# Order of the value preparation for sparse attention, relative to the retention and attention loops, for both 512-key halves

A Trainium2 kernel in Tile, reviewed for correctness before it was run.

## The reference

~~~python
import jax
import jax.numpy as jnp
from jax import lax
import numpy as np
D_MODEL = 1024
BATCH = 1
SEQ = 1024
DEPTH = 1
CHUNK = 64
Q_BLOCK = 128
PLE_DIM = 256
EPS = 1e-6
ROPE_THETA = 500000.0
RET_HEADS = 8
RET_DK = 64
RET_DV = 64
RET_THETA = 10000.0
RET_W = RET_HEADS * RET_DV
DSA_HEADS = 8
DSA_HEAD_DIM = 64
DSA_ROPE = DSA_HEAD_DIM // 4
DSA_NOPE = DSA_HEAD_DIM - DSA_ROPE
DSA_LATENT = 128
DSA_VDIM = 64
DSA_W = DSA_HEADS * DSA_VDIM
TOPK_MAX = 256
IDX_HEADS = 8
IDX_DIM = 32
IDX_ROPE = IDX_DIM // 4
MIX_W = RET_W + DSA_W
IN_SPLITS = (RET_HEADS * RET_DK, RET_HEADS * RET_DK, RET_W, RET_W,
             DSA_HEADS * DSA_HEAD_DIM, DSA_LATENT, DSA_ROPE, DSA_W,
             IDX_HEADS * IDX_DIM, IDX_DIM, IDX_HEADS)
IN_WIDTH = sum(IN_SPLITS)
kernel_name = "hybrid_retention_dsa_block"
def rms_norm(x, g):
    xf = x.astype(jnp.float32)
    y = xf * lax.rsqrt(jnp.mean(xf * xf, -1, keepdims=True) + EPS)
    return (y * g.astype(jnp.float32)).astype(x.dtype)
def head_group_norm(o, g):
    of = o.astype(jnp.float32)
    mu = jnp.mean(of, -1, keepdims=True)
    var = jnp.mean(jnp.square(of - mu), -1, keepdims=True)
    y = ((of - mu) * lax.rsqrt(var + EPS)).reshape(o.shape[:-2] + (-1,))
    return (y * g.astype(jnp.float32)).astype(o.dtype)
def rotary(x, pos, theta):
    r = x.shape[-1]
    inv = theta ** (-jnp.arange(0, r, 2, dtype=jnp.float32) / r)
    ang = pos.astype(jnp.float32)[:, None] * inv[None, :]
    shape = (ang.shape[0],) + (1,) * (x.ndim - 3) + (r // 2,)
    cos = jnp.cos(ang).reshape(shape)
    sin = jnp.sin(ang).reshape(shape)
    xf = x.astype(jnp.float32)
    x1, x2 = xf[..., : r // 2], xf[..., r // 2:]
    out = jnp.concatenate([x1 * cos - x2 * sin, x2 * cos + x1 * sin], -1)
    return out.astype(x.dtype)
def partial_rotary(x, pos, n_rot, theta):
    return jnp.concatenate([rotary(x[..., :n_rot], pos, theta), x[..., n_rot:]], -1)
def retention(q, k, v):
    B, S, H, dk = q.shape
    dv = v.shape[-1]
    nC = S // CHUNK
    dt = q.dtype
    log_g = jnp.log1p(-jnp.exp2(-5.0 - jnp.arange(H, dtype=jnp.float32)))
    n = jnp.arange(CHUNK, dtype=jnp.float32)
    intra = jnp.exp(log_g[:, None, None] * jnp.abs(n[:, None] - n[None, :]))
    zeta = jnp.exp(log_g[:, None] * (CHUNK - 1 - n)[None, :])
    xi = jnp.exp(log_g[:, None] * (n + 1.0)[None, :])
    chunk_decay = jnp.exp(log_g * CHUNK)[:, None, None]
    qc = q.reshape(B, nC, CHUNK, H, dk) * (dk ** -0.5)
    kc = k.reshape(B, nC, CHUNK, H, dk)
    vc = v.reshape(B, nC, CHUNK, H, dv)
    scores = jnp.einsum('bcnhd,bcmhd->bchnm', qc, kc) * intra.astype(dt)
    o_intra = jnp.einsum('bchnm,bcmhe->bcnhe', scores, vc)
    kv = jnp.einsum('bcmhd,bcmhe,hm->cbhde', kc, vc, zeta.astype(dt)).astype(jnp.float32)
    def step(state, kv_c):
        return chunk_decay * state + kv_c, state
    _, prev = lax.scan(step, jnp.zeros((B, H, dk, dv), jnp.float32), kv)
    o_cross = jnp.einsum('bcnhd,cbhde,hn->bcnhe', qc, prev.astype(dt), xi.astype(dt))
    return (o_intra + o_cross).reshape(B, S, H, dv)
def sparse_attention(q_nope, q_pe, c_kv, k_pe, q_idx, k_idx, w_idx, w_uk, w_uv):
    B, S = c_kv.shape[:2]
    n_sel = min(TOPK_MAX, S // 4)
    n_blk = S // Q_BLOCK
    q_lat = jnp.einsum('bshn,hnc->bshc', q_nope, w_uk)
    key_chunk = jnp.arange(S) // CHUNK
    scale = DSA_HEAD_DIM ** -0.5
    idx_scale = IDX_DIM ** -0.5
    gather = jax.vmap(lambda table, ids: table[ids])
    def to_blocks(a):
        return jnp.moveaxis(a.reshape((B, n_blk, Q_BLOCK) + a.shape[2:]), 1, 0)
    def block(args):
        blk, ql, qp, qi, wi = args
        t = blk * Q_BLOCK + jnp.arange(Q_BLOCK)
        valid = key_chunk[None, :] <= (t // CHUNK)[:, None]
        rel = jax.nn.relu(jnp.einsum('bthd,bsd->bths', qi, k_idx) * idx_scale)
        score = jnp.einsum('bth,bths->bts', wi, rel).astype(jnp.float32)
        score = jnp.where(valid[None], score, -jnp.inf)
        top_val, top_idx = lax.top_k(score, n_sel)
        sel_ok = jnp.isfinite(top_val)
        c_sel = gather(c_kv, top_idx)
        pe_sel = gather(k_pe, top_idx)
        logits = (jnp.einsum('bthc,btkc->bthk', ql, c_sel)
                  + jnp.einsum('bthr,btkr->bthk', qp, pe_sel)).astype(jnp.float32) * scale
        logits = jnp.where(sel_ok[:, :, None, :], logits, -jnp.inf)
        prob = jax.nn.softmax(logits, axis=-1).astype(c_kv.dtype)
        o_lat = jnp.einsum('bthk,btkc->bthc', prob, c_sel)
        return jnp.einsum('bthc,hcd->bthd', o_lat, w_uv)
    out = lax.map(block, (jnp.arange(n_blk), to_blocks(q_lat), to_blocks(q_pe),
                          to_blocks(q_idx), to_blocks(w_idx)))
    return jnp.moveaxis(out, 0, 1).reshape(B, S, DSA_HEADS, DSA_VDIM)
def setup_inputs(seed: int = 0) -> dict:
    key = jax.random.key(seed)
    ks = jax.random.split(key, 13)
    f32 = jnp.float32
    def normal(k, shape, scale):
        return jax.random.normal(k, shape, f32) * scale
    def gain(k, shape):
        return 1.0 + 0.01 * jax.random.normal(k, shape, f32)
    return {
        "x": normal(ks[0], (BATCH, SEQ, D_MODEL), 1.0),
        "p": normal(ks[1], (DEPTH, BATCH, SEQ, PLE_DIM), 1.0),
        "positions": jnp.arange(SEQ, dtype=jnp.int32),
        "norm_mix": gain(ks[2], (DEPTH, D_MODEL)),
        "w_in": normal(ks[3], (DEPTH, D_MODEL, IN_WIDTH), D_MODEL ** -0.5),
        "ret_norm": gain(ks[4], (DEPTH, RET_W)),
        "kv_norm": gain(ks[5], (DEPTH, DSA_LATENT)),
        "w_uk": normal(ks[6], (DEPTH, DSA_HEADS, DSA_NOPE, DSA_LATENT), DSA_NOPE ** -0.5),
        "w_uv": normal(ks[7], (DEPTH, DSA_HEADS, DSA_LATENT, DSA_VDIM), DSA_LATENT ** -0.5),
        "w_out": normal(ks[8], (DEPTH, MIX_W, D_MODEL), MIX_W ** -0.5),
        "norm_ple": gain(ks[9], (DEPTH, D_MODEL)),
        "w_ple_gate": normal(ks[10], (DEPTH, D_MODEL, D_MODEL), D_MODEL ** -0.5),
        "w_ple_proj": normal(ks[11], (DEPTH, PLE_DIM, D_MODEL), PLE_DIM ** -0.5),
        "norm_final": gain(ks[12], (D_MODEL,)),
    }
def reference(x, p, positions, norm_mix, w_in, ret_norm, kv_norm, w_uk, w_uv, w_out,
              norm_ple, w_ple_gate, w_ple_proj, norm_final):
    B, S, _ = x.shape
    split_at = np.cumsum(IN_SPLITS)[:-1].tolist()
    for i in range(DEPTH):
        h = rms_norm(x, norm_mix[i])
        proj = h @ w_in[i]
        (r_q, r_k, r_v, r_g, d_q, d_c, d_pe, d_g,
         i_q, i_k, i_w) = jnp.split(proj, split_at, axis=-1)
        r_q = rotary(r_q.reshape(B, S, RET_HEADS, RET_DK), positions, RET_THETA)
        r_k = rotary(r_k.reshape(B, S, RET_HEADS, RET_DK), positions, RET_THETA)
        r_v = r_v.reshape(B, S, RET_HEADS, RET_DV)
        ret = head_group_norm(retention(r_q, r_k, r_v), ret_norm[i]) * jax.nn.silu(r_g)
        d_q = d_q.reshape(B, S, DSA_HEADS, DSA_HEAD_DIM)
        q_pe = rotary(d_q[..., :DSA_ROPE], positions, ROPE_THETA)
        q_nope = d_q[..., DSA_ROPE:]
        c_kv = rms_norm(d_c, kv_norm[i])
        k_pe = rotary(d_pe, positions, ROPE_THETA)
        q_idx = partial_rotary(i_q.reshape(B, S, IDX_HEADS, IDX_DIM), positions, IDX_ROPE, ROPE_THETA)
        k_idx = partial_rotary(i_k, positions, IDX_ROPE, ROPE_THETA)
        w_idx = i_w * (IDX_HEADS ** -0.5)
        dsa = sparse_attention(q_nope, q_pe, c_kv, k_pe, q_idx, k_idx, w_idx,
                               w_uk[i], w_uv[i]).reshape(B, S, DSA_W) * jax.nn.silu(d_g)
        x = x + jnp.concatenate([ret, dsa], axis=-1) @ w_out[i]
        gate = jax.nn.sigmoid(rms_norm(x, norm_ple[i]) @ w_ple_gate[i])
        x = x + gate * (p[i] @ w_ple_proj[i])
    return rms_norm(x, norm_final)
_first_inputs = setup_inputs
def setup_inputs(seed=0):
    import zlib
    import numpy as np
    out = dict(_first_inputs(seed))
    spreads = {}
    factors = {}
    for name, (base, spread) in spreads.items():
        noise = np.random.default_rng([zlib.crc32(name.encode()), seed]).standard_normal(out[name].shape)
        drawn = base * np.exp(spread * noise) if base else spread * noise
        out[name] = jnp.asarray(drawn.astype(out[name].dtype))
    for name, factor in factors.items():
        out[name] = (out[name] * factor).astype(out[name].dtype)
    return out
_narrow_inputs = setup_inputs
def setup_inputs(seed=0):
    out = dict(_narrow_inputs(seed))
    wider = {'norm_mix': 6.57, 'ret_norm': 12.0, 'kv_norm': 12.0, 'norm_ple': 12.0, 'norm_final': 6.5}
    for name, times in wider.items():
        mean = out[name].mean()
        out[name] = (mean + times * (out[name] - mean)).astype(out[name].dtype)
    return out
_drawn_inputs = setup_inputs
def setup_inputs(seed=0):
    import zlib
    import numpy as np
    out = dict(_drawn_inputs(seed))
    spreads = {}
    factors = {'kv_norm': 3.049, 'norm_ple': 2.753}
    for name, (base, spread) in spreads.items():
        noise = np.random.default_rng([zlib.crc32(name.encode()), seed]).standard_normal(out[name].shape)
        drawn = base * np.exp(spread * noise) if base else spread * noise
        out[name] = jnp.asarray(drawn.astype(out[name].dtype))
    for name, factor in factors.items():
        out[name] = (out[name] * factor).astype(out[name].dtype)
    return out
~~~

## The kernel before

This version read memory that it had not written, or went out of bounds:

~~~text
RuntimeError: Attempt to read data for sbuf tensor vd0_3999 (id: 748) accessed memory that's potentially conflicting with
  - ql_2696 (line 189, 
~~~

Parts that the change does not touch are left out, as marked.

~~~python
import math
from contextlib import ExitStack
import numpy as np
import concourse.bass as bass
import concourse.tile as tile
from concourse import mybir
F32 = mybir.dt.float32
FR = mybir.dt.float32r
BF = mybir.dt.bfloat16
I32 = mybir.dt.int32
U16 = mybir.dt.uint16
AF = mybir.ActivationFunctionType
OP = mybir.AluOpType
AX = mybir.AxisListType
PSUM = bass.MemoryType.PSUM
DRAM = bass.MemoryType.DRAM
S = 1024
D = 1024
NT = 8
EPS = 1e-6
MAGIC = 12582912.0
def _cody():
# ... lines 23 to 27 left out
CODY = _cody()
PI_LO = float(np.nextafter(np.float32(math.pi), np.float32(0)))
O_RQ, O_RK, O_RV, O_RG, O_DQ, O_DC, O_DPE, O_DG, O_IQ, O_IK, O_IW = (
    0, 512, 1024, 1536, 2048, 2560, 2688, 2704, 3216, 3472, 3504)
GAM = [1.0 - 2.0 ** (-5 - h) for h in range(8)]
CI = 0
CV = CI + 128
CG = CV + 16
CM = CG + 512
CN = CM + 1024
WK = 9
TI = list(range(2, NT))
N6 = len(TI)
OFF = [64 * i * (i + 1) for i in range(NT + 1)]
NSC = OFF[NT]
def consts():
# ... lines 44 to 61 left out
    x[0:64] = np.tile(inv_pe, 8)
    x[64:96] = np.tile(inv_ix, 8)
# ... lines 64 to 127 left out
def _body(ctx, nc, tc, ap, dbg):
    V, A, G, T, Y = nc.vector, nc.scalar, nc.gpsimd, nc.tensor, nc.sync
    def f(t):
        return t.bitcast(F32)
    def pool(name, **kw):
        return tc.tile_pool(name=name, bufs=kw.pop("bufs", 1), reuse_waits="tile", **kw)
# ... lines 134 to 139 left out
    dram = ctx.enter_context(tc.tile_pool(name="dram", bufs=1, space=DRAM))
# ... lines 141 to 143 left out
    cst = cpool.tile([128, CG], F32, name="cst")
    vecs = cpool.tile([128, 17], F32, name="vecs")
    rstd = cpool.tile([128, NT], F32, name="rstd")
    wi = mpool.tile([128, NT, 8], F32, name="wi")
    bias = mpool.tile([128, NSC], BF, name="bias")
    ones1 = cpool.tile([128, 1], F32, name="ones1")
    mhalf = cpool.tile([128, 16], F32, name="mhalf")
# ... lines 151 to 153 left out
    d_x = dram.tile([2, 128, 2, S], F32, name="d_x")
    d_i = dram.tile([2, 256, S], F32, name="d_i")
    d_q = dram.tile([2, 384, S], F32, name="d_q")
    d_r = [dram.tile([2, 128, 2, S], F32, name=f"d_r{g}") for g in range(4)]
    d_n = [dram.tile([4, 128, 2, 256], F32, name=f"d_n{c}") for c in range(6)]
    d_mix = dram.tile([NT, 128, 512], F32, name="d_mix")
    d_xa = dram.tile([NT, 128, 1024], F32, name="d_xa")
    d_xb = dram.tile([NT, 128, 1024], F32, name="d_xb")
    ps = ctx.enter_context(ExitStack())
    psA = ps.enter_context(pool("psA", space=PSUM))
    def big():
        return psA.tile([128, S], F32, name="big", bufs=2)
    def nb():
        return psA.tile([128, 512], F32, name="nb", bufs=4)
# ... lines 168 to 170 left out
    xhi = [xpool.tile([128, S], FR, name=f"xhi{k}") for k in range(NT)]
    xlo = [xpool.tile([128, S], FR, name=f"xlo{k}") for k in range(NT)]
    def load_w(src, b):
        n = 512 // b * b
        raw = wpool.tile([128, 512], F32, name="wraw", bufs=4)[:, :n].rearrange("p (a b) -> p a b", b=b)
        Y.dma_start(raw, src)
        hi = wpool.tile([128, 512], FR, name="whi", bufs=6)[:, :n].rearrange("p (a b) -> p a b", b=b)
        lo = wpool.tile([128, 512], FR, name="wlo", bufs=6)[:, :n].rearrange("p (a b) -> p a b", b=b)
# ... lines 179 to 183 left out
    rstd_b = rpool.tile([128, S], F32, name="rstd_b")
    cg_t = rpool.tile([128, 512], F32, name="cg_t")
    wk_ = rt.enter_context(pool("work", bufs=WK))
    nsp = rt.enter_context(pool("gates", bufs=3))
    def wk(name, dt=F32):
        return wk_.tile([128, 1024], dt, name=name, tag="wk")
# ... lines 190 to 197 left out
    acc = p1p.tile([128, S], F32, name="acc")
    def load_x(k):
        raw = p1p.tile([128, S], F32, name="xraw", bufs=4)
# ... lines 201 to 210 left out
    posi = p1p.tile([128, S], I32, name="posi")
# ... lines 212 to 219 left out
    PI = [[nb(), nb()]]
# ... lines 221 to 239 left out
    def rsqrt(out, ssum, n, w):
        a = tiny.tile([128, 16], F32, name="rs_a")[:, :w]
        y = tiny.tile([128, 16], F32, name="rs_y")[:, :w]
        z = tiny.tile([128, 16], F32, name="rs_z")[:, :w]
# ... lines 244 to 249 left out
    cosr = rpool.tile([128, S], F32, name="cosr")
    sinr = rpool.tile([128, S], F32, name="sinr")
# ... lines 252 to 330 left out
    SL = {i: slice(OFF[i], OFF[i + 1]) for i in range(NT)}
    tk = ctx.enter_context(ExitStack())
    sc = tk.enter_context(pool("scores")).tile([128, NSC - OFF[2]], F32, name="sc")
    ix = ctx.enter_context(ExitStack())
    ixp = ix.enter_context(pool("idx"))
    ks = ixp.tile([96, S], FR, name="ks")
# ... lines 337 to 340 left out
    for i in TI:
        w = 128 * (i + 1)
        qs = ixp.tile([96, 8, 128], FR, name="qs", bufs=2)
# ... lines 344 to 365 left out
    def n_chunk(c, func):
        ws = [load_w(ap["w_n"][c, kg], 256) for kg in range(4)]
        for tg in range(2):
            for a in range(4):
                j = 4 * tg + a
                if a % 2 == 0:
                    pb = nb().rearrange("p (a b) -> p a b", b=256)
                    st = nsp.tile([128, 2, 256], F32, name="nst")
# ... lines 374 to 384 left out
    d_c = dram.tile([2, 128, S], F32, name="d_c")
# ... lines 386 to 395 left out
    rkv = cpool.tile([128, NT], F32, name="rkv")
# ... lines 397 to 431 left out
    tb = tkp.tile([128, NSC - OFF[2]], BF, name="tb")
    tl = tb.bitcast(U16)
    KS = {i: slice(OFF[i] - OFF[2], OFF[i + 1] - OFF[2]) for i in TI}
# ... lines 435 to 437 left out
    def small(name, dt=F32, bufs=2):
        return tkp.tile([128, N6], dt, name=name, bufs=bufs)
    def count(src, thr, op):
        cnt = small("cnt")
        for n, i in enumerate(TI):
            junk = tkp.tile([128, S], BF, name="junk", bufs=2)
# ... lines 444 to 470 left out
    for n, i in enumerate(TI):
        r = tkp.tile([128, S], F32, name="res")[:, :128 * (i + 1)]
# ... lines 473 to 496 left out
    for n, i in enumerate(TI):
        w = 128 * (i + 1)
        cum = tkp.tile([128, S], F32, name="res")[:, :w]
        eq = tkp.tile([128, S], BF, name="junk", bufs=2)[:, :w]
# ... lines 501 to 516 left out
    def bank(name, bufs=1):
        return psC.tile([128, 512], F32, name=name, bufs=bufs)
# ... lines 519 to 521 left out
    cm_t = rk_.tile([128, 1024], F32, name="cm_t")
    retn_b = rk_.tile([128, 512], F32, name="retn_b")
# ... lines 524 to 526 left out
    def retention(g, hf):
        ts = slice(512 * hf, 512 * hf + 512)
        qst = [rp_.tile([128, 512], FR, name=f"qst{h}") for h in range(2)]
        kst = [rp_.tile([128, 512], FR, name=f"kst{h}") for h in range(2)]
        kl = rp_.tile([128, 512], FR, name="kl")
        def row(hl, r0):
            return d_r[g][hl, r0:r0 + 32, :, ts].rearrange("r x t -> (r x) t")
        vr = rp_.tile([128, 4, 128], F32, name="vr")
        gt = rp_.tile([128, 4, 128], F32, name="gt")
# ... lines 536 to 546 left out
        vt = rp_.tile([128, 4, 2, 2, 64], FR, name="vt")
# ... lines 548 to 552 left out
        kn = rp_.tile([128, 4, 2, 128], FR, name="kn")
# ... lines 554 to 562 left out
        if hf == 0:
            states[g] = rp_.tile([128, NT, 64], F32, name="st")
# ... lines 565 to 570 left out
            T.matmul(o, kn[:, c, 0], vt[:, c, :, 1], start=False, stop=False)
            T.matmul(o, kn[:, c, 1], vt[:, c, :, 0], start=False, stop=True)
            for h in range(2):
                r = slice(64 * h, 64 * h + 64)
                s1 = 4 * hf + c + 1
                if s1 == 1:
                    V.tensor_copy(st[r, 1], o[r, h])
                else:
                    V.scalar_tensor_tensor(st[r, s1], st[r, s1 - 1], gcol[r], o[r, h], op0=OP.mult, op1=OP.add)
        sx = [rp_.tile([128, 2, 4, 64], FR, name=f"sx{h}") for h in range(2)]
        cs = slice(1, 4) if hf == 0 else slice(0, 4)
        ss = slice(1, 4) if hf == 0 else slice(4, 8)
        for h in range(2):
            r = slice(64 * h, 64 * h + 64)
            o = slice(64 - 64 * h, 128 - 64 * h)
            x = sx[h]
            A.activation(x[r, 0, cs], st[r, ss], AF.Copy, scale=gcol[r])
            V.scalar_tensor_tensor(x[r, 1, cs], st[r, ss], gcol[r], f(x)[r, 0, cs], op0=OP.mult, op1=OP.subtract)
            Y.dma_start(f(x)[o, :, cs], f(x)[r, :, cs])
        og = rp_.tile([128, 4, 2, 64], F32, name="og")
        mk = cm_t[:, 256 * g:256 * g + 256].rearrange("p (h t) -> p h t", h=2)
        sh, sl_ = [], []
        for h in range(2):
            r = slice(64 * h, 64 * h + 64)
            pm = bank("ra" if h == 0 else "rb").rearrange("p (c t) -> p c t", c=4)
            for c in range(4):
                tsl = slice(128 * c, 128 * c + 128)
                T.matmul(pm[:, c], kst[h][:, tsl], qst[h][:, tsl], start=True, stop=False)
                T.matmul(pm[:, c], kl[r, tsl], qst[h][r, tsl], start=False, stop=True)
            sm = rp_.tile([128, 4, 128], F32, name="sm")
            sh.append(rp_.tile([128, 4, 128], FR, name=f"sh{h}", bufs=1))
            sl_.append(rp_.tile([128, 4, 128], FR, name=f"sl{h}", bufs=1))
            V.tensor_tensor(out=sm, in0=pm, in1=mk[:, h:h + 1].to_broadcast([128, 4, 128]), op=OP.mult)
            A.activation(sh[h], sm, AF.Copy)
            G.tensor_tensor(out=sl_[h], in0=sm, in1=f(sh[h]), op=OP.subtract)
        for c2 in range(2):
            po = bank("ra" if c2 == 0 else "rb").rearrange("p (c h l d) -> p c h l d", c=2, h=2, l=2)
            for cc in range(2):
                c = 2 * c2 + cc
                tsl = slice(128 * c, 128 * c + 128)
                for h in range(2):
                    o = po[:, cc, h]
                    T.matmul(o, sh[h][:, c], vt[:, c, h], start=True, stop=False)
                    if hf or c:
                        T.matmul(o, qst[h][:, tsl], sx[h][:, :, c], start=False, stop=False)
                    T.matmul(o[:, 0], sl_[h][:, c], vt[:, c, h, 0], start=False, stop=True)
            V.tensor_reduce(og[:, 2 * c2:2 * c2 + 2].rearrange("p c h d -> p (c h) d"),
                            po.rearrange("p c h l d -> p (c h) d l"), AX.X, OP.add)
        o3 = og.rearrange("p c h d -> p (c h) d")
        su = tiny.tile([128, 8], F32, name="su")
        V.tensor_reduce(su, o3, AX.X, OP.add)
        V.tensor_scalar(su, su, -1.0 / 64.0, None, op0=OP.mult)
        G.tensor_tensor(out=o3, in0=o3, in1=su[:, :, None].to_broadcast([128, 8, 64]), op=OP.add)
        sq = rp_.tile([128, 8, 64], F32, name="sq", tag="vr")
        A.activation(sq, o3, AF.Square)
        vs = tiny.tile([128, 8], F32, name="vs")
        V.tensor_reduce(vs, sq, AX.X, OP.add)
        rv = tiny.tile([128, 8], F32, name="rv")
        rsqrt(rv, vs, 64, 8)
        V.tensor_tensor(out=o3, in0=o3, in1=rv[:, :, None].to_broadcast([128, 8, 64]), op=OP.mult)
        G.tensor_tensor(out=gt, in0=og.rearrange("p c h d -> p c (h d)"), in1=gt, op=OP.mult)
        Y.dma_start(d_mix[4 * hf:4 * hf + 4, :, 128 * g:128 * g + 128].rearrange("j p c -> p j c"), gt)
    da = ctx.enter_context(ExitStack())
    dkA = da.enter_context(pool("dsak0"))
    dw_ = da.enter_context(pool("dsaw", bufs=2))
    dp = ctx.enter_context(ExitStack())
    dp_ = dp.enter_context(pool("dsap"))
    ckh = dp_.tile([128, S], FR, name="ckh")
    ckl = dp_.tile([128, S], FR, name="ckl")
    Y.dma_start(f(ckh), d_c[0])
    Y.dma_start(f(ckl), d_c[1])
    def small_w(src, n, name):
        raw = dw_.tile([128, S], F32, name="wsr", tag="lm", bufs=4)[:, :n]
        hi = dp_.tile([128, n], FR, name=name + "h")
        lo = dp_.tile([128, n], FR, name=name + "l")
        Y.dma_start(raw, src)
        A.activation(hi, raw, AF.Copy)
        G.tensor_tensor(out=lo, in0=raw, in1=f(hi), op=OP.subtract)
        return hi, lo
    ukh, ukl = small_w(ap["w_uk"].rearrange("c h n -> c (h n)"), 1024, "uk")
    uvh, uvl = small_w(ap["w_uv"], 512, "uv")
    def lg_tile():
        return bank("lg", 3)
    PARTS = []
    def new_part(pool_, n):
        kk = pool_.tile([128, 8, 512], FR, name=f"kk{n}")
        kl = pool_.tile([128, 4, 512], FR, name=f"kl{n}")
        vd = pool_.tile([128, 4, 8, 2, 64], FR, name=f"vd{n}")
        PARTS.append((kk, kl, vd))
    def prep_v(j):
        vd = PARTS[j // 4][2][:, j % 4]
        pv = lg_tile()
        tsl = slice(128 * j, 128 * j + 128)
        T.matmul(pv, ckh[:, tsl], uvh, start=True, stop=False)
        T.matmul(pv, ckh[:, tsl], uvl, start=False, stop=False)
        T.matmul(pv, ckl[:, tsl], uvh, start=False, stop=True)
        pv4 = pv.rearrange("p (a d) -> p a d", d=64)
        A.activation(vd[:, :, 0], pv4, AF.Copy)
        V.tensor_tensor(out=vd[:, :, 1], in0=pv4, in1=f(vd)[:, :, 0], op=OP.subtract)
    def prep_k(n, h):
        kk, kl = PARTS[n][0][:, h], PARTS[n][1][:, h // 2]
        r = slice(64 * (h % 2), 64 * (h % 2) + 64)
        sl = slice(512 * n, 512 * n + 512)
        w = slice(128 * h, 128 * h + 128)
        pk = lg_tile()
        T.matmul(pk, ukh[:, w], ckh[:, sl], start=True, stop=False)
        T.matmul(pk, ukh[:, w], ckl[:, sl], start=False, stop=False)
        T.matmul(pk, ukl[:, w], ckh[:, sl], start=False, stop=True)
        A.activation(kk, pk, AF.Copy)
        V.tensor_tensor(out=kl[r], in0=pk[r], in1=f(kk)[r], op=OP.subtract)
        for p0, t, hl in ((0, kk, 0), (64, kk, 0), (r.start, kl, 1)):
            Y.dma_start(f(t)[p0:p0 + 16], d_x[hl, 104:112, :, sl].rearrange("j x t -> (j x) t"))
    blocks = {}
    def start_block(i):
        tsl = slice(256 * i, 256 * i + 256)
        q = []
        for hh in range(2):
            t = dw_.tile([128, 2, 2, 256], FR, name="qd", bufs=3)
            q.append(t)
            for n in range(2):
                for par in range(2):
                    p0 = 64 * (n ^ par)
                    Y.dma_start(f(t)[p0:p0 + 16, :, par], d_x[n, 32 * hh:32 * hh + 32, :, tsl].rearrange(
                        "(h two j) x t -> two (j x) h t", two=2, j=8)[par])
                    Y.dma_start(f(t)[p0 + 16:p0 + 64, :, par], d_q[n, 192 * hh:192 * hh + 192, tsl].rearrange(
                        "(h two j) t -> two j h t", two=2, j=48)[par])
        gd = dw_.tile([128, 2, 512], F32, name="gd", bufs=1)
        for c in range(2):
            Y.dma_start(gd[:, :, 256 * c:256 * c + 256], d_n[4 + c][i])
        od = dw_.tile([128, 2, 8, 64], F32, name="od", bufs=2)
        den = tiny.tile([128, 2, 8], F32, name="den")
        blocks[i] = q, gd, od, den
    def attend(i, h):
        q, gd, od, den = blocks[i]
        q = q[h // 4][:, h // 2 % 2, h % 2]
        r = slice(64 * (h % 2), 64 * (h % 2) + 64)
        mxv = tiny.tile([128, 4], F32, name="mxv")
        pt = []
        for a in range(2):
            j = 2 * i + a
            w = 128 * (j + 1)
            tsl = slice(128 * a, 128 * a + 128)
            lm = dw_.tile([128, S], F32, name="lm", bufs=4)
            mx = mxv[:, a:a + 1]
            part = mxv[:, 2 + a:3 + a]
            for n, c0 in enumerate(range(0, w, 512)):
                c1 = min(w, c0 + 512)
                kk, kl = PARTS[n][0][:, h], PARTS[n][1][:, h // 2]
                lg = lg_tile()[:, :c1 - c0]
                T.matmul(lg, q[:, tsl], kk[:, :c1 - c0], start=True, stop=False)
                T.matmul(lg, q[r, tsl], kl[r, :c1 - c0], start=False, stop=True)
                V.tensor_tensor_reduce(out=lm[:, c0:c1], in0=lg, in1=bias[:, OFF[j] + c0:OFF[j] + c1], scale=1.0,
                                       scalar=-3.0e38 if c0 == 0 else part, op0=OP.add, op1=OP.max,
                                       accum_out=part if c1 < w else mx)
            V.tensor_scalar(mx, mx, -0.125, None, op0=OP.mult)
            A.activation(lm[:, :w], lm[:, :w], AF.Exp, bias=mx, scale=0.125, accum_out=den[:, a, h:h + 1])
            pt.append(lm)
        ot = bank("oo")[:, :256]
        n_s = 2 * i + 2
        for s0 in range(0, n_s, 2):
            last = s0 == 2 * i
            tp = bank("tp", 2)
            cols = []
            o = 0
            for s in (s0, s0 + 1):
                ks_ = slice(128 * s, 128 * s + 128)
                c0 = o
                for a in range(2):
                    if last and s == s0 + 1 and a == 0:
                        continue
                    T.transpose(tp[:, o:o + 128], pt[a][:, ks_], ident)
                    o += 128
                cols.append((s, c0, o))
            th = dw_.tile([128, 512], FR, name="th")
            tl_ = dw_.tile([128, 512], FR, name="tl")
            A.activation(th[:, :o], tp[:, :o], AF.Copy)
            V.tensor_tensor(out=tl_[:, :o], in0=tp[:, :o], in1=f(th)[:, :o], op=OP.subtract)
            for s, c0, c1 in cols:
                q0 = 256 - (c1 - c0)
                v2 = PARTS[s // 4][2][:, s % 4, h].rearrange("p l d -> p (l d)")
                end = s == n_s - 1
                T.matmul(ot[:, q0:], v2, th[:, c0:c1], start=s == 0, stop=False, skip_group_check=end)
                T.matmul(ot[:, q0:], v2, tl_[:, c0:c1], start=False, stop=s >= n_s - 2, skip_group_check=end)
        os_ = dw_.tile([128, 256], F32, name="os")
        A.activation(os_, ot, AF.Copy)
        tbp = bank("oo").rearrange("p (j d) -> p j d", d=128)
        for a in range(2):
            T.transpose(tbp[:, a], os_[:, 128 * a:128 * a + 128], ident)
        V.tensor_reduce(od[:, :, h], tbp[:, 0:2].rearrange("p j (l d) -> p j d l", l=2), AX.X, OP.add)
    def end_block(i):
        q, gd, od, den = blocks[i]
        rd = tiny.tile([128, 2, 8], F32, name="rd")
        V.reciprocal(rd, den)
        G.tensor_tensor(out=od, in0=od, in1=rd[:, :, :, None].to_broadcast([128, 2, 8, 64]), op=OP.mult)
        o2 = od.rearrange("p a h d -> p a (h d)")
        G.tensor_tensor(out=o2, in0=o2, in1=gd, op=OP.mult)
        return o2
    new_part(dkA, 0)
    start_block(0)
    start_block(1)
    for n in range(8):
        retention(n // 2, n % 2)
        if n < 4:
            prep_v(n)
        prep_k(0, n)
        attend(0, n)
    mixed = {0: end_block(0)}
    for h in range(8):
        attend(1, h)
    mixed[1] = end_block(1)
    rp.close()
    wo_s = ctx.enter_context(ExitStack())
    wo_ = wo_s.enter_context(pool("wo", side="right", bufs=4))
    ow_ = wo_s.enter_context(pool("outw", side="right", bufs=2))
    dkB = da.enter_context(ExitStack())
    dkB_ = dkB.enter_context(pool("dsak1", side="right"))
    new_part(dkB_, 1)
    def prep_wo(k):
        raw = ow_.tile([128, 1024], F32, name="twr")
        Y.dma_start(raw, ap["w_out"][k])
        hi = wo_.tile([128, 1024], FR, name="woh")
        lo = wo_.tile([128, 1024], FR, name="wol")
        A.activation(hi, raw, AF.Copy)
        G.tensor_tensor(out=lo, in0=raw, in1=f(hi), op=OP.subtract)
        return hi, lo
    def project(src, ws, base, dst):
        pt = bank("ra")
        for k in range(4):
            T.transpose(pt[:, 128 * k:128 * k + 128], src[:, 128 * k:128 * k + 128], ident)
        hi = ow_.tile([128, 512], FR, name="mTh", bufs=1)
        lo = ow_.tile([128, 512], FR, name="mTl", bufs=1)
        A.activation(hi, pt, AF.Copy)
        V.tensor_tensor(out=lo, in0=pt, in1=f(hi), op=OP.subtract)
        xt = ow_.tile([128, D], F32, name="xt", tag="twr")
        Y.dma_start(xt, base)
        for nh in range(2):
            sl = slice(512 * nh, 512 * nh + 512)
            po = bank("rb")
            for k in range(4):
                ks_ = slice(128 * k, 128 * k + 128)
                wh, wl = ws[k]
                T.matmul(po, hi[:, ks_], wh[:, sl], start=k == 0, stop=False)
                T.matmul(po, hi[:, ks_], wl[:, sl], start=False, stop=False)
                T.matmul(po, lo[:, ks_], wh[:, sl], start=False, stop=k == 3)
            V.tensor_tensor(out=xt[:, sl], in0=po, in1=xt[:, sl], op=OP.add)
        Y.dma_start(dst, xt)
    start_block(2)
    wr = [prep_wo(k) for k in range(4)]
    for n in range(8):
        if n < 4:
            prep_v(4 + n)
        prep_k(1, n)
        attend(2, n)
        mr = ow_.tile([128, 512], F32, name="mr", bufs=1)
        Y.dma_start(mr, d_mix[n])
        project(mr, wr, ap["x"][128 * n:128 * n + 128, :], d_xa[n])
    dp.close()
    mixed[2] = end_block(2)
    start_block(3)
    wd = [prep_wo(4 + k) for k in range(4)]
    for h in range(8):
        attend(3, h)
        if h > 1:
            project(mixed[(h - 2) // 2][:, h % 2], wd, d_xa[h - 2], d_xb[h - 2])
    mixed[3] = end_block(3)
    for j in (6, 7):
        project(mixed[3][:, j % 2], wd, d_xa[j], d_xb[j])
    dkB.close()
    da.close()
    wo_s.close()
    ps.close()
    mid.close()
    psD = ps.enter_context(pool("psD", space=PSUM))
    tl2 = ctx.enter_context(ExitStack())
    wt_ = tl2.enter_context(pool("tailw"))
    tw_ = tl2.enter_context(pool("tail", bufs=2))
    nf_b = wt_.tile([128, D], F32, name="nf_b")
    G.dma_start(nf_b, rows_to_all(ap["norm_final"], D))
    def prep_w(src, name, col=None):
        raw = tw_.tile([128, 1024], F32, name="twr", bufs=4)
        Y.dma_start(raw, src)
        hi = wt_.tile([128, 1024], FR, name=name + "h")
        lo = wt_.tile([128, 1024], FR, name=name + "l")
        if col is None:
            A.activation(hi, raw, AF.Copy)
            G.tensor_tensor(out=lo, in0=raw, in1=f(hi), op=OP.subtract)
        else:
            A.activation(hi, raw, AF.Copy, scale=col)
            V.scalar_tensor_tensor(lo, raw, col, f(hi), op0=OP.mult, op1=OP.subtract)
        return hi, lo
    wp = [prep_w(ap["w_ple"][k], f"wp{k}") for k in range(2)]
    wg = [prep_w(ap["w_gate"][k], f"wg{k}", vecs[:, 8 + k:9 + k]) for k in range(8)]
    def transposed(src, name):
        hi = tw_.tile([128, 8, 128], FR, name=name + "h", tag="tTh")
        lo = tw_.tile([128, 8, 128], FR, name=name + "l", tag="tTl")
        pt = psD.tile([128, 8, 128], F32, name="pt", tag="pp", bufs=4)
        for k in range(8):
            T.transpose(pt[:, k], src[:, 128 * k:128 * k + 128], ident)
        A.activation(hi, pt, AF.Copy)
        V.tensor_tensor(out=lo, in0=pt, in1=f(hi), op=OP.subtract)
        return hi, lo
    def gemm(hi, lo, ws, name):
        po = psD.tile([128, 1024], F32, name=name, tag="pp", bufs=4)
        n = len(ws)
        for k in range(n):
            wh, wl = ws[k]
            for m, (a, b) in enumerate(((hi[k], wh), (hi[k], wl), (lo[k], wh))):
                for nh in range(2):
                    sl = slice(512 * nh, 512 * nh + 512)
                    T.matmul(po[:, sl], a, b[:, sl], start=k == 0 and m == 0, stop=k == n - 1 and m == 2)
        return po
    for j in range(NT):
        xt = tw_.tile([128, D], F32, name="xt", bufs=4)
        Y.dma_start(xt, d_xb[j])
        sq = tw_.tile([128, D], F32, name="sqx")
        s1 = tiny.tile([128, 1], F32, name="s1")
        A.activation(sq, xt, AF.Square, accum_out=s1)
        r1 = tiny.tile([128, 1], F32, name="r1")
        rsqrt(r1, s1, D, 1)
        V.tensor_scalar(r1, r1, 0.5, None, op0=OP.mult)
        pr = tw_.tile([128, 2, 128], F32, name="pr")
        Y.dma_start(pr, ap["pT"][:, 128 * j:128 * j + 128].rearrange("(k p) t -> p k t", p=128))
        ph = tw_.tile([128, 2, 128], FR, name="ph")
        pl = tw_.tile([128, 2, 128], FR, name="pl")
        A.activation(ph, pr, AF.Copy)
        G.tensor_tensor(out=pl, in0=pr, in1=f(ph), op=OP.subtract)
        hi, lo = transposed(xt, "xT")
        pp = gemm([ph[:, k] for k in range(2)], [pl[:, k] for k in range(2)], wp, "ple")
        pg = gemm([hi[:, k] for k in range(8)], [lo[:, k] for k in range(8)], wg, "pg")
        A.activation(sq, pg, AF.Tanh, scale=r1)
        V.scalar_tensor_tensor(sq, sq, 1.0, pp, op0=OP.add, op1=OP.mult)
        V.scalar_tensor_tensor(xt, sq, 0.5, xt, op0=OP.mult, op1=OP.add)
        A.activation(sq, xt, AF.Square, accum_out=s1)
        rsqrt(r1, s1, D, 1)
        V.scalar_tensor_tensor(xt, xt, r1, nf_b, op0=OP.mult, op1=OP.mult)
        Y.dma_start(ap["out"][128 * j:128 * j + 128, :], xt)
def kernel(**inputs):
    import concourse.bacc as bacc
    from concourse.bass_utils import run_bass_kernel_spmd
    arrays = layout(**inputs)
    nc = bacc.Bacc("TRN2", target_bir_lowering=False, num_devices=1)
    ap = {}
    for name, a in arrays.items():
        ap[name] = nc.dram_tensor("in_" + name, a.shape, mybir.dt.from_np(a.dtype), kind="ExternalInput").ap()
    ap["out"] = nc.dram_tensor("out", (S, D), F32, kind="ExternalOutput").ap()
    with tile.TileContext(nc, schedule_with_timeline_sim=True) as tc:
        body(nc, tc, ap)
    r = run_bass_kernel_spmd(nc, [{"in_" + k: v for k, v in arrays.items()}], core_ids=[0])
    return r.results[0]["out"].reshape(1, S, D)
~~~

## The change

The kernel interleaves retention, key preparation and per-head attention so that the engines overlap. The value tiles `vd0` and `vd1` hold every head of a 128-key block at once, while keys are prepared head by head. The change builds all four value blocks of a half before the first `attend` that uses that half. Key preparation stays interleaved head by head, just ahead of its use.

~~~diff
--- before.py
+++ after.py
@@ -767,12 +767,12 @@
         return o2
     new_part(dkA, 0)
     start_block(0)
     start_block(1)
+    for j in range(4):
+        prep_v(j)
     for n in range(8):
         retention(n // 2, n % 2)
-        if n < 4:
-            prep_v(n)
         prep_k(0, n)
         attend(0, n)
     mixed = {0: end_block(0)}
     for h in range(8):
@@ -815,11 +815,11 @@
             V.tensor_tensor(out=xt[:, sl], in0=po, in1=xt[:, sl], op=OP.add)
         Y.dma_start(dst, xt)
     start_block(2)
     wr = [prep_wo(k) for k in range(4)]
+    for j in range(4, 8):
+        prep_v(j)
     for n in range(8):
-        if n < 4:
-            prep_v(4 + n)
         prep_k(1, n)
         attend(2, n)
         mr = ow_.tile([128, 512], F32, name="mr", bufs=1)
         Y.dma_start(mr, d_mix[n])
~~~

## The check

The check is the build for the chip, then a run in the instruction-level simulator with its race detector on. The run must end, and the outputs must be finite and agree with the reference within bounds. The ways it can end:

A. it passes
B. a data race: two accesses to the same memory (SBUF, PSUM or DRAM) that nothing orders, a PSUM bank conflict among them
C. a semaphore race: a wait that different increments can meet, or an increment or clear that is not ordered with a wait and can change what the wait sees
D. deadlock or hang: instructions wait on each other for ever, whether the build finds the cycle, the simulator stops, or the run times out
E. NaN or inf turns up in an output or on the way
F. wrong values: finite, but they differ from the reference by more than the check allows
G. a read of memory that was never written or still holds another tile's data, or an access out of bounds
H. the build refuses the kernel: no space, an operand or instruction that the hardware rules do not allow, or a check of the builder such as low-precision accumulation
I. the chip stops the program with an error

## The review, before the run

**The reported read.** `attend(0, h)` has `n_s = 2*0 + 2 = 2`, so its inner loop reads `PARTS[s // 4][2][:, s % 4, h]` for s = 0 and 1.
- The old loop had run only `prep_v(0)` when `attend(0, 0)` was traced. `vd0[:, 1]` was therefore read before any write, while its bytes still belonged to `ql`. That matches the message.
- Now `prep_v(0..3)` precede the loop. Each writes both planes, `vd[:, :, 0]` on ScalarE and `vd[:, :, 1]` on VectorE, for all eight heads.
- `attend(1, h)` reads s = 0..3, all written.

**The same pattern in the second half.** `attend(2, n)` reads s = 0..5, so it needs `vd1[:, 0]` and `vd1[:, 1]` at n = 0. The old order had only block 4 there. `for j in range(4, 8): prep_v(j)` now covers it, and `attend(3, h)` reads s up to 7. Both sites are repaired.

**Keys.** `prep_k(n, h)` writes `kk[:, h]` on 128 partitions and `kl[r, h // 2]` on the half that `attend` reads for that head.
- The rope rows come by DMA after VectorE has read `f(kk)[r]`; Tile orders that write after the read.
- Blocks 2 and 3 take columns 512 onward from `PARTS[1]`, prepared for head n just before `attend(2, n)`.

**Queries.** For each `par`, n = 0 and 1 fill both 64-row halves (16 + 48 rows each), so all 128 contraction rows are written. The hi part sits at `r`, which is what `q[r, tsl]` multiplies with `kl[r]`.

**PSUM.** The `lg` 3, `tp` 2, `oo`, `ra` and `rb` tiles make eight banks.
- The moved `prep_v` calls use `lg` in code order and depend only on `ckh`, `ckl`, `uvh`, `uvl`. They add no edge towards retention.
- In `ot`, s = 0 starts on all 256 columns. The last s adds to columns 128..255 without a start. The PSUM page of the Trainium skill says such a matmul accumulates where the bit is set, as it is here.
- In `po`, each (cc, h) group finishes before the next `start=True` clears the bank's bits.

**Slots.**
- `qd` has 3 buffers and four tiles are requested early. The fourth waits for `attend(0, 3)`, which does not need it.
- `gd` has one buffer, and block 1's load waits for `end_block(0)`.
- `od` has 2 buffers and is the tight one. `attend(2, 0)` writes the third `od`, which needs `mixed[0]` released by the `project` calls at h = 2, 3 of the later loop.
- Those calls need `wd`, which needs the eight `project(mr, wr, ...)` calls. None of these reads block 2's attention, so there is no cycle, only heavy reordering.
- The third `od` takes the slot of `mixed[0]`. The fourth then waits for `mixed[1]`, also free of block 3's attention.
- The earlier version had these same chains and got through the build into the simulator.

**Unwritten reads elsewhere.**
- `sx` at c = 0 of the first half is not written, and `if hf or c` skips it.
- `st` slots 1..7 are the only ones read.
- `tp` and `th` are read only up to `o`, which is 384 in the last pair.
- `den` and `od` receive all eight heads before `end_block`.
- `d_xa` is written for all eight tiles before the later `project` calls read it, and `d_xb` before the tail reads it.

**Numerics.** Scores use qhi·khi + qlo·khi + qhi·klo. Probabilities and values are both split hi/lo. Exp uses bias −0.125·max with scale 0.125. For w > 512 the running maximum chains through `part`. The tail's gate is 0.5·(1 + tanh(z/2)), as it should be.

**Least trust.** Everything after the first probability-value matmul had not been shown to run: the two-part maximum in blocks 2 and 3, the right-side pools that reuse retention's memory, and the `od` recycling. The omitted top-k code could still give wrong values, but nothing visible points there.

A 0.69, B 0.04, C 0.01, D 0.04, E 0.03, F 0.10, G 0.06, H 0.02, I 0.01

Forecast: A.

## The result

The version passed the check.

## Why

**The value tiles.** Tile builds its dependencies from the order in which the code writes instructions, so a reader placed before its writer gets no wait for it.
- `attend(0, h)` has `n_s = 2 * i + 2`, which is 2. It therefore reads `PARTS[s // 4][2][:, s % 4, h]` for blocks 0 and 1.
- In the earlier version only `prep_v(0)` stood before `attend(0, 0)`, so block 1 of `vd0` was read before its write. From head 1 on, block 1 was there. By this count head 0 of block 0 is the only early read of `vd0`.
- The earlier run stopped on a read of `vd0_3999` whose bytes conflicted with `ql_2696`. With the two loops moved and nothing else changed, the check passes. That pair of runs decides the cause.

**The second site.** `attend(2, 0)` has `n_s` = 6, so it reads blocks 0 and 1 of `vd1` (s = 4 and 5).
- The old loop had prepared only block 4 there. Repairing the first loop alone would have left this early read of `vd1` in place (not run).
- `for j in range(4, 8)` stands after `new_part(dkB_, 1)` and before `dp.close()`. It must stand after `new_part(dkB_, 1)`: earlier, `PARTS[1]` does not exist.

**Why the keys could stay interleaved.** `prep_v(j)` fills one key block for all heads, while `attend` wants all needed blocks of one head. `prep_k(n, h)` fills 512 keys for one head, and `attend` reads exactly that head. Head 0's keys are complete when `attend(0, 0)` is written.

**The `lg` banks.** The moved calls take `lg` slots ahead of `prep_k` and `attend`. They read only `ckh`, `ckl`, `uvh` and `uvl`, and `retention` as printed uses `ra` and `rb` instead. Their writes also wait for the earlier tiles whose bytes `vd0` and `vd1` reuse, such as `ql`. The pass shows that the new order closes no cycle.

**The `od` slots.** There are two buffers.
- The third `od` is first written in `attend(2, 0)`. The readers that release the first `od` stand later in the code, in the `project` calls at h = 2 and 3 of the last attention loop.
- So the later-written `project` calls must run first. They need `wd`, the `ra`, `rb`, `mTh`, `mTl` and `twr` slots, and `d_xa[0]` and `d_xa[1]`. None of these depends on block 2's attention.
- Had the reads of `mixed[0]` in those two calls depended on block 2's attention, the third `od` would have waited on its own result (not run).

**The output accumulator.** The first matmul of s = 0 starts on all 256 columns of `ot`. The last s adds to columns 128 to 255, whose written-bits are set. The `start=s == 0` flag keeps the written-bits from being cleared again while `ot` accumulates.

**What is not settled.** The pass gives no margin: neither the size of the error nor the distance from a scheduling deadlock is shown. The top-k, bias and projection code is partly left out, so its correctness rests on the pass alone. The tool message is cut off and names no trip; the trip above comes from counting.

## On a chip

The pass leaves open the accuracy of the activation functions on hardware: the Trainium skill's page "ScalarE: Activation LUTs" gives a measured `exp` error of up to 165 ULP for inputs in [1, 2), and how closely the simulator follows it is not shown. How exactly a chip multiplies the `float32r` hi/lo pairs, on which the score and value products rest, is supported by nothing shown.

## The review in hindsight

The forecast was right. The deciding step was to count `n_s = 2*0 + 2 = 2` against the one `prep_v` call that stood before `attend(0, 0)`. That explained the reported read of `vd0`.

The review then repeated the count for `attend(2, n)` with s up to 5 and found that the second loop had the same early read and the same repair. Without that second count, a pass could not have been argued.

It also worked out the `od` recycling, where the releasing calls stand later in the code than the waiting write. It traced their need for `wd` back to the eight earlier `project` calls and found no dependence on block 2's attention. It also noted that the earlier version had the same chain and had already got through the build, and the chain held.

The 0.10 on wrong values was fair, since the value sums had not been shown to finish before and the top-k code is partly left out. One sentence was too broad: the moved calls do not depend only on `ckh`, `ckl`, `uvh` and `uvl`, since their writes also wait for the earlier tiles whose bytes `vd0` and `vd1` reuse. That did not change the outcome.

## What to carry to other kernels

When a producer fills one slice across an axis and its consumer reads across the other axis, interleaving them trip by trip needs, at each trip, the consumer's whole range to be written by code that stands above it. Count the consumer's inner loop at each trip, the first above all, against the producer calls that precede it in code order. When such a fault is found at one site, make the same count at every site with the same loop shape, since a run may stop at the first.
